# A change to a kernel

A Trainium2 kernel in raw Bass. Each change is traced through the code before it is run; then its result is given, and at the end why.

## The inputs

From the reference program:

~~~python
D_MODEL = 2048
BATCH = 1
SEQ = 256
DEPTH = 1
D_MIX = D_MODEL
DA_WIDTH = D_MIX // 2
DA_HEADS = 8
DA_V_DIM = DA_WIDTH // DA_HEADS
DA_HEAD_DIM = DA_V_DIM // 2
HG_WIDTH = D_MIX - DA_WIDTH
HG_HEADS = 8
HG_V_DIM = HG_WIDTH // HG_HEADS
HG_K_DIM = 128
HG_KEY_WIDTH = HG_HEADS * HG_K_DIM
HG_CHUNK = 64
SPLIT_SIZES = (DA_WIDTH, DA_WIDTH, DA_WIDTH, HG_KEY_WIDTH, HG_KEY_WIDTH, HG_WIDTH, HG_WIDTH)
D_IN = sum(SPLIT_SIZES)
Q_BLOCK = 128
NUM_BUCKETS = 32
MAX_DISTANCE = 128
N_MEM = 256
MEM_HEADS = 4
MEM_HEAD_DIM = D_MODEL // MEM_HEADS
D_FF = 5632
CONV_WIDTH = 3
EPS = 1e-6
CHUNK = 64
HEAD_DIM = 128
D_MIX_2 = D_MODEL
W_A = 6 * HEAD_DIM
W_B = 6 * HEAD_DIM
N_POOL_GROUPS = 4
POOL_WINDOWS = (2, 4, 8, 16)
G_C = HEAD_DIM
W_C = N_POOL_GROUPS * G_C
D_IN_TOT = 3 * W_A + 2 * W_B + W_C
K_SHORT = 3
K_CONFORMER = 31
K_FFN = 3
RMS_EPS = 1e-6
LN_EPS = 1e-5
_drawn_inputs = setup_inputs
def setup_inputs(seed=0):
    out = dict(first_inputs(seed))
    for name, value in second_inputs(seed + 1).items():
        if name != "x":
            out[name + "_2"] = value
    return out
def setup_inputs(seed=0):
    import zlib
    import numpy as np
    out = dict(_drawn_inputs(seed))
    spreads = {}
    factors = {'lam_q1': 8.0,
     'norm_mem_w': 4.077,
     'mem_kv_norm_w': 2.868,
     'conv_b': 3.121,
     'conv_b_bias_2': 6.047,
     'ln_b_bias_2': 8.0,
     'conv_ffn_bias_2': 7.009}
    for name, (base, spread) in spreads.items():
        noise = np.random.default_rng([zlib.crc32(name.encode()), seed]).standard_normal(out[name].shape)
        drawn = base * np.exp(spread * noise) if base else spread * noise
        out[name] = __import__('jax').numpy.asarray(drawn.astype(out[name].dtype))
    for name, factor in factors.items():
        out[name] = (out[name] * factor).astype(out[name].dtype)
    return out
~~~

## The kernel

This version passes the check below. Parts that the changes do not touch are left out, as marked.

~~~python
import concourse.bass as bass
from concourse import mybir
from contextlib import ExitStack, contextmanager
F32 = mybir.dt.float32
F32R = mybir.dt.float32r
U32 = mybir.dt.uint32
ALU = mybir.AluOpType
ACT = mybir.ActivationFunctionType
AX = mybir.AxisListType.X
P = 128
TOK = 256
DM = 2048
KT = DM // P
FF = 5632
FT = FF // P
HEADS = 8
CH = 64
# ... lines 18 to 20 left out
CONF_TAPS = 31
WB = 768
SLOTS = 4
CW = 1024
BANK = 512
# ... lines 26 to 28 left out
BIAS_SCALE = 8.0
# ... lines 30 to 32 left out
UPAD = 2
PPAD = 16
GPAD = CONF_TAPS - 1
# ... lines 36 to 48 left out
    for name, tiles, blocks, kt, token_major, reader in GEMMS:
        g = Gemm()
        g.name, g.tiles, g.blocks, g.kt, g.token_major, g.reader = name, tiles, blocks, kt, token_major, reader
        g.chunks = kt * tiles // 8
        g.first_chunk = chunk
        g.first_block = block
        g.banks = tiles // 2
        g.first_evac = evac[reader]
        g.before = found[GEMMS[len(found) - 1][0]] if found else None
# ... lines 58 to 60 left out
        g.end_chunk = chunk
        g.end_evac = evac[reader]
        found[name] = g
    return found, chunk
STATS = [("da_fm", 0), ("mem_k", 1), ("mem_q", 0), ("up", 1), ("conf", 0), ("up_2", 0), ("up_2", 1), ("down_2", 0)]
STD_END = [2, 4, 5, 6, 8, 9, 10, 11]
def sum_banks(gemms):
    return [3 + 4 * ((gemms[name].first_block + (n not in (3, 5, 6, 7))) % 2) for n, (name, _) in enumerate(STATS)]
# ... lines 69 to 75 stand in the diff
    for name, n, by_dve in GROUPS:
        ready[name], src[name] = r, s
# ... lines 78 to 85 stand in the diff
    ("conv_w", 3 * 2 * FT), ("conv_b", 2 * FT), ("conv_ffn_w_2", 3 * 2 * FT), ("conv_ffn_bias_2", 2 * FT),
    ("conv_a_w_2", 18), ("conv_b_w_2", 6 * CONF_TAPS), ("conv_b_bias_2", 6), ("ln_b_gain_2", 6),
    ("ln_b_bias_2", 6), ("pool_scale_2", 4), ("hg_lb_raw", 16), ("da_subln_w", 1), ("hg_norm_w", 1),
]
PCOL = {}
# ... lines 91 to 102 left out
def spread(ap, n):
    dims = [list(d) for d in ap.ap]
    return bass.AP(ap.tensor, ap.offset, [dims[0], [0, n]] + dims[1:])
# ... lines 106 to 108 left out
LEVELS, CARRY, NHG = 0, 7 * P, 7 * P + TOK
class Steps:
    def __init__(self, eng, sem, count=0):
        self.eng, self.sem, self.n, self.off = eng, sem, count, 0
    def inc(self, ins):
        ins.then_inc(self.sem, 1)
        self.n += 1
        return self.n + self.off
    def wait(self, value=None):
        self.eng.wait_ge(self.sem, self.n + self.off if value is None else value)
# ... lines 119 to 126 left out
def build(nc, A):
    GM, NCHUNK = plan()
    READY, SRC = group_plan()
    SUM_BANK = sum_banks(GM)
    ctx = ExitStack()
    with ctx:
        at = [16512]
# ... lines 134 to 141 left out
        def sem(name):
            return ctx.enter_context(nc.semaphore(name))
        raw = place("raw", [P, SLOTS, CW])
        w_hi = place("w_hi", [P, SLOTS, CW], F32R)
        w_lo = place("w_lo", [P, SLOTS, CW], F32R)
# ... lines 147 to 161 left out
        KB = 1024
# ... lines 163 to 172 left out
        hbuf = inside("hbuf", [P, 4, 2, TOK], 84 * KB)
# ... lines 174 to 176 left out
        bias = inside("bias", [P, HEADS, TOK], 56 * KB)
# ... lines 178 to 206 left out
        y_hi = inside("y_hi", [P, KT, TOK], 0, F32R)
        y_lo = inside("y_lo", [P, KT, TOK], 16 * KB, F32R)
        glu = inside("glu", [P, 6, GPAD + TOK], 32 * KB)
        acc = inside("acc", [P, 6, TOK], 39 * KB)
# ... lines 211 to 213 left out
        ya = inside("ya", [P, 2, TOK], 58 * KB)
# ... lines 215 to 218 left out
        lnz = inside("lnz", [P, 6, TOK], 77 * KB)
        yres = place("yres", [P, KT, 2, TOK], F32, offset=op_at)[:, :, 0]
        ps = ctx.enter_context(nc.psum_tensor("ps", [P, 8, BANK], F32))
        rel_dram = nc.dram_tensor("rel_dram", [HEADS, NREL], F32, kind="Internal").ap()
        def pc(name, i=0, n=1):
            return par[:, PCOL[name] + i:PCOL[name] + i + n]
        def cc(name, i=0, n=P):
            return con[:, CCOL[name] + i:CCOL[name] + i + n]
        ident, ones = cc("ident"), cc("ones")
        raw_loaded = [sem(f"raw_loaded{i}") for i in range(SLOTS)]
        params_loaded, consts_loaded, norm_loaded = sem("params_loaded"), sem("consts_loaded"), sem("norm_loaded")
        small_cleared = sem("small_cleared")
        x_loaded = [sem(f"x_loaded{j}") for j in range(KT // 2)]
        mem_loaded, pool_w_loaded = sem("mem_loaded"), sem("pool_w_loaded")
        table_loaded, rel_stored, rel_loaded = sem("table_loaded"), sem("rel_stored"), sem("rel_loaded")
# ... lines 234 to 240 stand in the diff
        dve_steps, act_steps = sem("dve_steps"), sem("act_steps")
        rel_sum, rel_copied, bias_flipped, bias_made = (sem(n) for n in ("rel_sum", "rel_copied", "bias_flipped", "bias_made"))
        lam_summed, lam_exped, lb_shifted, lb_exped = (sem(n) for n in ("lam_summed", "lam_exped", "lb_shifted", "lb_exped"))
        logits_done, negmax_done, probs_done, attn_done = (sem(n) for n in ("logits_done", "negmax_done", "probs_done", "attn_done"))
        attn_turned, attn_t_done, av_done, da_copied = (sem(n) for n in ("attn_turned", "attn_t_done", "av_done", "da_copied"))
        head_sq, head_mean, head_rstd = sem("head_sq"), sem("head_mean"), sem("head_rstd")
        gate_act, forget_made, log_made, cum_made = (sem(n) for n in ("gate_act", "forget_made", "log_made", "cum_made"))
        cum_exp, kdec_exp, kdec_made = sem("cum_exp"), sem("kdec_exp"), sem("kdec_made")
        kdec_turned, kdec_t_done, diff_made, diff_exp = (sem(n) for n in ("kdec_turned", "kdec_t_done", "diff_made", "diff_exp"))
        level_in, level_mm, level_kept = sem("level_in"), sem("level_mm"), sem("level_kept")
        outer_done, state_made, rec_done, rec_copied = (sem(n) for n in ("outer_done", "state_made", "rec_done", "rec_copied"))
        mlogits_done, mneg_done, mprobs_done, mnormed = (sem(n) for n in ("mlogits_done", "mneg_done", "mprobs_done", "mnormed"))
        mturned, mp_t_done, mpv_done = sem("mturned"), sem("mp_t_done"), sem("mpv_done")
        conv_read, silu_done = sem("conv_read"), sem("silu_done")
        first_kept, up_scaled, tap_made = sem("first_kept"), sem("up_scaled"), sem("tap_made")
# ... lines 256 to 263 stand in the diff
        HOSTS = ("hg_i", 0), ("hg_fm", 0), ("hg_fm", 1), ("hg_fm", 2)
        HOST_PE = [3, 5, 7, 9, 11, 13, 15]
        HOST_EW = [c + 2 for c in HOST_PE]
        def results(parity, i):
            return ps[:, 4 * parity + i].rearrange("p (a t) -> p a t", a=2)
        def run_product(eng, g, split, piece, first=None, extra=None, also=None, slots=None, loops=()):
            base = g.first_chunk // SLOTS
            per = g.chunks // SLOTS
            def one(b, parity):
                static = isinstance(b, int)
                for k in range(SLOTS, g.chunks + SLOTS):
                    if not (g.name == "down_2" and static and b == g.blocks - 1 and k >= g.chunks):
                        split(base + per * b + k // SLOTS, k % SLOTS)
                    if static and b == 0:
                        if first:
                            first(k)
                    else:
                        for i in ([k - SLOTS] if slots is None else slots.get(k, ())):
                            piece(b - 1, i, 1 - parity)
                    if also:
                        also(b, k)
                    if extra and static and b == g.blocks - 1:
                        extra(k)
            one(0, g.first_block % 2)
            last = g.blocks - 1 if extra or also else g.blocks
            pairs = (last - 1) // 2
            if pairs < 2 or also:
                pairs = 0
            if pairs:
                par0 = (g.first_block + 1) % 2
                with eng.Fori(0, pairs) as m:
                    with ExitStack() as inner:
                        for steps, count in loops:
                            inner.enter_context(steps.loop(m, pairs, 2 * count))
                        for d in range(2):
                            one(2 * m + (1 + d), (par0 + d) % 2)
            for b in range(1 + 2 * pairs, g.blocks):
                one(b, (g.first_block + b) % 2)
        def run_halves(eng, g, split, pieces, first, extra=None, loops=()):
# ... lines 303 to 315 left out
            pairs = (g.blocks - 2) // 2 if loops is not None else 0
# ... lines 317 to 332 left out
        def tail(g, piece, at=None):
# ... lines 334 to 338 left out
        def by_slot(fn, k0, pairs):
            def go(k):
                if 0 <= k - k0 < len(pairs):
                    fn(pairs[k - k0])
            return go
        def both(*fns):
            def go(k):
                for fn in fns:
                    fn(k)
            return go
        def at_slot(slot, fn):
            def go(k):
                if k == slot:
                    fn()
            return go
        def host_banks(host):
            return 4 * ((GM[host[0]].first_block + host[1] + 1) % 2)
        def memory_banks(turn):
            return host_banks(("mem_q", 1)) if turn == 0 else host_banks(("mem_o", 0))
        PAIRS_AT_ONCE = {4: (0, 1), 5: (2, 3)}
        MEM_PE = [2, 3, 4, 6, 7, 8, 10]
# ... lines 360 to 366 stand in the diff
            sp.dma_start(raw[:, 0], A["weights"][0]).then_inc(raw_loaded[0], 16)
            sp.dma_start(par[:, norm0], A["params"][:, norm0]).then_inc(norm_loaded, 16)
            for j in range(KT // 2):
                sp.dma_start(x[:, 2 * j:2 * j + 2], A["x"][:, 2 * j:2 * j + 2]).then_inc(x_loaded[j], 16)
                if 0 < j < SLOTS:
                    sp.dma_start(raw[:, j], A["weights"][j]).then_inc(raw_loaded[j], 16)
            def whole_chunks(first, end):
                with sp.Fori(first // SLOTS, end // SLOTS) as i:
                    for s in range(SLOTS):
                        sp.wait_ge(chunk_split, SLOTS * i + s - (SLOTS - 1))
                        sp.dma_start(raw[:, s], A["weights"][SLOTS * i + s]).then_inc(raw_loaded[s], 16)
            columns = A["weights"].rearrange("c p w -> p c w")
            def half_blocks(g):
                with sp.Fori(0, g.blocks // 2) as i:
                    for h in range(2):
                        for c in range(g.chunks):
# ... lines 383 to 385 left out
                            src = two[:, :, h * 512:(h + 1) * 512]
                            dst = raw[:, s].rearrange("p (c w) -> p c w", c=2)
                            sp.wait_ge(chunk_split, g.first_chunk + 2 * g.chunks * i + (n - (SLOTS - 1)))
                            sp.dma_start(dst, src).then_inc(raw_loaded[s], 16)
# ... lines 390 to 396 stand in the diff
        def _(pool):
            pool.wait_ge(x_loaded[1], 16)
            pool.dma_start(relb[0:33, :], A["rel_bias"]).then_inc(table_loaded, 16)
            pool.dma_start(onehot[:, :], A["onehot"]).then_inc(table_loaded, 16)
            pool.dma_start(flip[:, :], A["flip"]).then_inc(table_loaded, 16)
            pool.wait_ge(x_loaded[5], 16)
            rest = slice(PCOL["norm_mix_w"] + KT, NPAR)
            pool.dma_start(par[:, rest], A["params"][:, rest]).then_inc(params_loaded, 16)
            pool.dma_start(con[:, :], A["consts"]).then_inc(consts_loaded, 16)
            pool.dma_start(lam_in[:, :, :], A["lam"].partition_broadcast(P)).then_inc(consts_loaded, 16)
            steps = Steps(pool, pool_steps)
            TT = nc.gpsimd.tensor_tensor
# ... lines 409 to 449 left out
            pool.dma_start(hg_con[:, :], A["hg_consts"]).then_inc(hg_con_loaded, 16)
            pool.wait_ge(level_in, 6)
            pool.dma_start(x[:, :, :], A["x"]).then_inc(x_reloaded, 16)
            pool.wait_ge(operand_ready, READY["mix_h"] + 4)
            pool.dma_start(mem_x[:, :, :], A["mem"]).then_inc(mem_loaded, 16)
            sums(mem_x, once(mem_loaded))
            pool.wait_ge(std_ready, STD_END[1])
            sums(x, of_x(0))
            pool.wait_ge(std_ready, STD_END[2])
            sums(x, of_x(1))
            pool.wait_ge(operand_ready, READY["down"] + FT)
# ... lines 461 to 472 stand in the diff
            pool.wait_ge(std_ready, STD_END[5])
            sums(x, of_x(4))
            pool.wait_ge(operand_ready, READY["down_2"] + FT)
            half_sums(GM["down_2"].first_evac)
            for j in range(8):
                pool.wait_ge(x_updated, 8 * 5 + j + 1)
                pool.dma_start(A["out"][:, 2 * j:2 * j + 2], x[:, 2 * j:2 * j + 2]).then_inc(stored, 16)
            pool.wait_ge(stored, 8 * 16)
        @block.scalar
        def _(act):
            steps = Steps(act, act_steps)
            def split(u, s):
                act.wait_ge(raw_loaded[s], 16 * u + 16)
                if not isinstance(u, int) or u > 0:
                    act.wait_ge(chunk_used, SLOTS * u + (s - SLOTS + 1))
                nc.scalar.activation(w_hi[:, s], raw[:, s], ACT.Copy).then_inc(hi_rounded, 1)
            def read_out(ins):
                ins.then_inc(act_evac, 1)
            def block_done(g, b):
                act.wait_ge(chunk_used, g.first_chunk + g.chunks * b + g.chunks)
            def nothing(b, i, parity):
                pass
            def take_token_major(g, dst, slot):
                def piece(b, i, parity):
# ... lines 497 to 499 left out
                    read_out(nc.scalar.activation(dst(b, i), ps[:, 4 * parity + i], ACT.Copy,
                                                  scale=small[:, 56 + 2 * slot + i // 2:57 + 2 * slot + i // 2]))
                return piece
            def root(n, by_token=False):
# ... lines 504 to 506 left out
                if by_token:
                    nc.scalar.activation(small[:, 56 + 2 * slot:58 + 2 * slot], ps[:, SUM_BANK[n], TOK:TOK + 2], ACT.Sqrt,
                                         scale=1.0 / DM, bias=cc("eps", 0, 1)).then_inc(std_ready, 1)
            def round_pair(j, src, col, ready):
                ready(j)
                for e in range(2):
                    ins = nc.scalar.activation(op_hi[:, 2 * j + e], src[:, 2 * j + e], ACT.Copy, scale=col(2 * j + e))
# ... lines 514 to 648 left out
            def memory_attention(turn, t):
                bank0 = memory_banks(turn)
                if t < 4:
                    item = 4 * turn + t
                    act.wait_ge(mneg_done, item + 1)
                    nc.scalar.activation(mp[:, item % 2], ps[:, bank0, 0:TOK], ACT.Exp, scale=M_SCALE,
                                         bias=small[:, 8 + item % 2:9 + item % 2],
# ... lines 656 to 674 left out
            def feed_forward(g, gd, turn, n, w, bname):
# ... lines 676 to 682 left out
                def taps(b, kind):
# ... lines 684 to 689 left out
                    for t in range(4):
                        ins = nc.scalar.activation(buf[:, t], up[:, t, UPAD:UPAD + TOK], ACT.Identity,
                                                   scale=par[:, bass.ds(PCOL[w] + 4 * FT + kind * FT + t + 4 * b, 1)],
                                                   bias=par[:, bass.ds(PCOL[bname] + kind * FT + t + 4 * b, 1)])
# ... lines 694 to 716 left out
            def two_roots():
                root(4)
                act.wait_ge(second_square, 1)
                nc.scalar.activation(rstd[:, 1], rstd[:, 1], ACT.Sqrt, scale=1.0 / DM, bias=cc("eps", 0, 1)).then_inc(std_ready, 1)
            def conf_gate(b):
                act.wait_ge(dve_evac, GM["conf"].first_evac + 2 * b + 2)
                nc.scalar.activation(ub[:, 1], ub[:, 1], ACT.Sigmoid).then_inc(conf_gated, 1)
            def beside_conf(b, k):
                if (b, k) == (1, 6):
# ... lines 726 to 744 stand in the diff
            def pool_out():
                act.wait_ge(pool_mixed, 1)
                for i in range(4):
                    steps.inc(nc.scalar.activation(pa[:, i, PPAD:PPAD + TOK], ps[:, 3 + 4 * (i // 2), (i % 2) * TOK:(i % 2 + 1) * TOK], ACT.Copy,
                                                   scale=pc("pool_scale_2", i)))
                for j in range(2):
# ... lines 751 to 778 stand in the diff
                        block_done(g, b)
                    read_out(nc.scalar.activation(yres[:, 8 * b + 2 * i:8 * b + 2 * i + 2], results(parity, i), ACT.Copy))
                return piece
            def last_y(g, turn):
                piece, parity = take_y(g), (g.first_block + 1) % 2
                block_done(g, 1)
                for i in range(4):
                    nc.scalar.activation(hbuf[:, i], results(parity, i), ACT.Square).then_inc(y_squared, 1)
                for i in range(4):
# ... lines 788 to 794 stand in the diff
            gate = feed_forward(GM["up_2"], GM["down_2"], 1, 6, "conv_ffn_w_2", "conv_ffn_bias_2")
            run_halves(act, GM["up_2"], split, gate, by_slot(up_2_pair, SLOTS, range(4, 8)))
            run_product(act, GM["down_2"], split, take_y(GM["down_2"]), last_pieces(GM["up_2"], gate), slots=y_slots)
            last_y(GM["down_2"], 1)
        @block.vector
        def _(dve):
            steps = Steps(dve, dve_steps)
            upd = Steps(dve, x_updated)
            STT = nc.vector.scalar_tensor_tensor
            TT = nc.vector.tensor_tensor
            TS = nc.vector.tensor_scalar
            def split(u, s):
                dve.wait_ge(hi_rounded, SLOTS * u + (s + 1))
                TT(w_lo[:, s], raw[:, s], w_hi[:, s].bitcast(F32), ALU.subtract).then_inc(chunk_split, 1)
            def nothing(b, i, parity):
                pass
            def block_done(g, b):
                dve.wait_ge(chunk_used, g.first_chunk + g.chunks * b + g.chunks)
# ... lines 813 to 834 left out
            def rest_of(hi, lo, src, q):
                dve.wait_ge(operand_hi, q + 1)
                TT(lo, src, hi.bitcast(F32), ALU.subtract).then_inc(operand_ready, 1)
            def low_pair(stage, src, col):
                def go(j):
                    dve.wait_ge(operand_hi, READY[stage] + j + 1)
                    for e in range(2):
                        t = 2 * j + e
                        ins = STT(op_lo[:, t], src[:, t], col(t), op_hi[:, t].bitcast(F32), ALU.mult, ALU.subtract)
# ... lines 844 to 1087 left out
            def feed_forward(g, gd, turn, n, w, bname):
# ... lines 1089 to 1100 left out
                def conv(b, kind, tap):
# ... lines 1102 to 1104 left out
                    for t in range(4):
                        if tap == 0:
                            steps.wait(ts[t])
                        ins = STT(buf[:, t], up[:, t, tap:tap + TOK], col(tap, kind, t, b), buf[:, t], ALU.mult, ALU.add)
# ... lines 1109 to 1112 left out
                def product(b):
                    dve.wait_ge(silu_done, turn * g.blocks // 2 + b + 1)
                    dve.wait_ge(conv_read, read0 + 2 * b + 2)
                    TT(cv[:, :], cg[:, :], cv[:, :], ALU.mult).then_inc(operand_src, 4)
# ... lines 1117 to 1143 left out
            def add_two(b, kind, k, parity):
# ... lines 1145 to 1149 left out
                at = 8 * b + 4 * kind + 2 * i
# ... lines 1151 to 1172 left out
            def conf_out(b):
                g = GM["conf"]
                block_done(g, b)
                if b:
                    dve.wait_ge(conf_used, b)
                for i in range(2):
                    scale_out(ub[:, i], (g.first_block + b) % 2, i, 1)
# ... lines 1180 to 1208 stand in the diff
                if (b, k) in CONF_AT:
                    conf_out(b - 1)
                if (b, k - 1) in CONF_AT:
                    conf_glu(b - 1)
                if (b == 1 and k > 9) or (b == 2 and k > 5):
                    some_taps(4)
            run_product(dve, GM["conf"], split, nothing, also=beside_conf,
# ... lines 1216 to 1223 stand in the diff
                steps.inc(TT(pad(dst, n, 0), pad(src, n, 0), pad(src, n, 1 << n), ALU.add))
                steps.wait()
            def pool_means():
                for n in range(4):
# ... lines 1228 to 1231 left out
                for n in range(4):
                    s = (pa if n % 2 == 0 else pb)[:, n, PPAD:PPAD + TOK]
                    ins = TT(s, s, px[:, n, PPAD:PPAD + TOK], ALU.subtract)
                ins.then_inc(pool_made, 1)
            def gated_out(b):
                g = GM["gated"]
                block_done(g, b)
                if b:
                    dve.wait_ge(operand_src, SRC["gated"] + b)
                for i in range(3):
                    scale_out(ua[:, i], (g.first_block + b) % 2, i, 1)
            def gated_conv(b):
                dve.wait_ge(dve_evac, GM["gated"].first_evac + 3 * b + 3)
                t = steps.inc(TT(cvp[:, :, UPAD:UPAD + TOK], ua[:, 1], ua[:, 2], ALU.mult))
# ... lines 1246 to 1252 stand in the diff
                    for e in range(2):
                        steps.wait(ts[e])
                        ts[e] = steps.inc(STT(ya[:, e], cvp[:, e, tap:tap + TOK], pc("conv_a_w_2", 6 * tap + 2 * b + e), ya[:, e], ALU.mult, ALU.add))
# ... lines 1256 to 1262 stand in the diff
                for e in range(2):
                    ins = STT(x[:, 2 * j + e], x[:, 2 * j + e], pc("final_norm_w", 2 * j + e), rstd[:, 0], ALU.mult, ALU.mult)
# ... lines 1265 to 1278 stand in the diff
                        take(GM["pool"], lambda b, i: px[:, 2 * i:2 * i + 2, PPAD:PPAD + TOK], 1)(0, 0, GM["pool"].first_block % 2)
                        take(GM["pool"], lambda b, i: px[:, 2 * i:2 * i + 2, PPAD:PPAD + TOK], 1)(0, 1, GM["pool"].first_block % 2)
                    if k == 5:
                        dve.wait_ge(dve_evac, GM["pool"].end_evac)
# ... lines 1283 to 1290 left out
                if b == 1:
                    if k == 5:
                        gated_conv(0)
                    if k == 6:
                        for j in range(2):
                            rest_of(y_hi[:, 2 * j:2 * j + 2], y_lo[:, 2 * j:2 * j + 2], pa[:, 2 * j:2 * j + 2, PPAD:PPAD + TOK], READY["pool"] + j)
                    if k == 9:
                        gated_low(0)
# ... lines 1299 to 1317 stand in the diff
                    if j >= 4:
                        upd.wait(upd.n - 3)
                    for e in range(2):
                        steps.inc(STT(hbuf[:, j % 4, e], yres[:, 2 * j + e], pc(name, 2 * j + e), rstd[:, 0], ALU.mult, ALU.mult))
                    steps.wait()
                    t = x[:, 2 * j:2 * j + 2]
# ... lines 1324 to 1331 stand in the diff
            for j in range(5):
                if j < 4:
                    add_norm(j)
                if j:
# ... lines 1336 to 1343 left out
                add_norm(j)
        @block.tensor
        def _(pe):
            def mm(out, lhsT, rhs, start, stop):
# ... lines 1348 to 1354 stand in the diff
                            past, pb_ = order[g.first_block + b - 2]
                            pe.wait_ge(evacs[past.reader], past.first_evac + past.banks * (pb_ + 1))
                    else:
                        pe.wait_ge(evacs[g.reader], g.first_evac + g.banks * b - g.banks)
                    for c in range(g.chunks):
                        if at:
                            at(b, c)
                        s = c % SLOTS
# ... lines 1363 to 1369 stand in the diff
                                for half in range(2):
                                    out = ps[:, 4 * parity + 2 * tok + half]
                                    cs = slice(half * BANK, (half + 1) * BANK)
                                    mm(out, hi[:, c, ts], w_hi[:, s, cs], c == 0, False)
                                    mm(out, hi[:, c, ts], w_lo[:, s, cs], False, False)
                                for half in range(2):
                                    out = ps[:, 4 * parity + 2 * tok + half]
                                    cs = slice(half * BANK, (half + 1) * BANK)
                                    last = mm(out, lo[:, c, ts], w_hi[:, s, cs], False, c == g.chunks - 1)
# ... lines 1379 to 1389 stand in the diff
                    one(b, (g.first_block + b) % 2)
                pairs = (g.blocks - peeled) // 2
                if pairs < 2:
                    pairs = 0
# ... lines 1394 to 1399 left out
            def product_halves(g, both, ready, at=None, peeled=2):
                def one(b, parity):
# ... lines 1402 to 1407 left out
                    for c in range(g.chunks):
# ... lines 1409 to 1411 left out
                        pe.wait_ge(chunk_split, g.first_chunk + g.chunks * b + (c + 1))
                        if static and b == 0:
                            pe.wait_ge(operand_ready, ready(2 * c + 1))
                        for j in range(8):
                            k, t = divmod(8 * c + j, 4)
                            cs = slice(j * P, (j + 1) * P)
# ... lines 1418 to 1422 left out
                pairs = (g.blocks - peeled) // 2
# ... lines 1424 to 1427 left out
            def sums(n, by_token=False, weighted=False):
                pe.wait_ge(sums_ready, n + 1)
                bank = SUM_BANK[n]
# ... lines 1431 to 1440 left out
            def beside(n, by_token=False, more=None):
                def at(b, c):
# ... lines 1443 to 1618 left out
            def beside_mem_o(b, c):
                if (b, c) == (0, 0):
                    pe.wait_ge(operand_ready, READY["mem_o"] + 4)
# ... lines 1622 to 1626 left out
            def beside_up(g, n):
                def at(b, c):
# ... lines 1629 to 1635 left out
            product_halves(GM["down"], gu, each("down"), None, 4)
            def pool_mix():
                pe.wait_ge(pool_made, 1)
                pe.wait_ge(pool_w_loaded, 16)
# ... lines 1640 to 1674 stand in the diff
                for e in range(2):
                    mm(ps[:, bank, 0:TOK], ones, sumsq[:, e], e == 0, False)
                for i in range(4):
                    pe.wait_ge(y_squared, 4 * turn + i + 1)
# ... lines 1679 to 1698 left out
def _constants():
# ... lines 1700 to 1705 left out
    levels, half = [], CH // 2
# ... lines 1707 to 1719 left out
def kernel(**inputs):
# ... lines 1721 to 1727 left out
    weights = [_tiles(part(i)) for i in (0, 1, 2, 5, 4, 3, 6)]
# ... lines 1729 to 1733 left out
    conf, pool = 3 * WB, 5 * WB
# ... lines 1735 to 1757 left out
    feed, A = {}, {}
    for n, v in arrays.items():
        feed[f"in_{n}"] = np.ascontiguousarray(v)
        A[n] = nc.dram_tensor(f"in_{n}", v.shape, mybir.dt.from_np(v.dtype), kind="ExternalInput").ap()
# ... lines 1762 to 1766 left out
~~~

## The check

Each version is built for the chip and then run in the instruction-level simulator with its race detector on. The run must end, and the outputs must be finite and agree with the reference within bounds. A version can fail by a data race, a semaphore race, a deadlock, NaN or inf, wrong values, a read of memory that it has not written, or a refusal by the build. The simulator fills memory that was never written with NaN and refuses most reads of bytes that still belong to an earlier tile. The race detector takes semaphore waits and drains, with what follows from them, as order. Queue order serves between TensorE's matmuls and transposes, except in the row-tile case below; on another engine it does not order a compute instruction's write after an earlier compute instruction's read, whatever the distance. It also counts as data races, when nothing orders them, two engines on one PSUM bank and 32-partition quadrant, reads included; two matmuls from different row tiles of one tiling mode into one bank and quadrant; and two Pool instructions in which different Q7 cores both read or both write the same 16 partitions, the cores being counted from each operand's start partition. A wait on an engine's compute instruction covers its earlier compute instructions. Most reads of SBUF or PSUM bytes last written under another tensor's name are refused, padding included.

## Change 1, to the kernel above

~~~diff
--- before.py
+++ after.py
@@ -69,7 +69,7 @@
 GROUPS = [
     ("in", 8, False), ("mix_a", 4, True), ("mix_h", 4, True), ("mem", 8, False), ("mem_q", 8, False),
     ("mem_o", 8, False), ("up", 8, False), ("down", FT, True), ("in_2", 8, False),
-    ("pool", 2, False), ("gated", 1, True), ("conf", 3, False), ("gated_on", 2, True), ("up_2", 8, False), ("down_2", FT, True),
+    ("pool", 2, False), ("gated", 3, True), ("conf", 3, False), ("up_2", 8, False), ("down_2", FT, True),
 ]
 def group_plan():
     ready, src, r, s = {}, {}, 0, 0
@@ -78,8 +78,7 @@
         r += n
         s += n if by_dve else 0
     return ready, src
-def gated_group(of, b):
-    return of["gated"] if b == 0 else of["gated_on"] + b - 1
+OUT_2_ROWS = [0, 1, 2, 3, 10, 11, 12, 13, 14, 15, 4, 5, 6, 7, 8, 9]
 PARAMS = [
     ("norm_mix_w", KT), ("norm_mem_w", KT), ("mem_kv_norm_w", KT), ("norm_ffn_w", KT), ("final_norm_w", KT),
     ("norm_mix_pre_2", KT), ("norm_mix_post_2", KT), ("norm_ffn_pre_2", KT), ("norm_ffn_post_2", KT),
@@ -234,7 +233,7 @@
         hi_rounded, chunk_split, chunk_used = sem("hi_rounded"), sem("chunk_split"), sem("chunk_used")
         act_evac, dve_evac, x_updated = sem("act_evac"), sem("dve_evac"), sem("x_updated")
         hg_con_loaded, pool_steps, sums_ready = sem("hg_con_loaded"), sem("pool_steps"), sem("sums_ready")
-        w_pair_made, taps_shared, y_squared, y_sq_used = (sem(n) for n in ("w_pair_made", "taps_shared", "y_squared", "y_sq_used"))
+        w_pair_made, first_taps, y_squared, y_sq_used = (sem(n) for n in ("w_pair_made", "first_taps", "y_squared", "y_sq_used"))
         root_ready, sum_done, second_square, conf_gated = (sem(n) for n in ("root_ready", "sum_done", "second_square", "conf_gated"))
         operand_src, operand_hi, operand_ready = sem("operand_src"), sem("operand_hi"), sem("operand_ready")
         std_ready = sem("std_ready")
@@ -256,8 +255,7 @@
         conf_used, pool_made, pool_mixed = (sem(n) for n in ("conf_used", "pool_made", "pool_mixed"))
         ln_src, ln_mean, ln_centred, ln_sq, ln_var, ln_std, ln_scaled, ln_read = (
             sem(n) for n in ("ln_src", "ln_mean", "ln_centred", "ln_sq", "ln_var", "ln_std", "ln_scaled", "ln_read"))
-        shared_ready, stored = sem("shared_ready"), sem("stored")
-        shared_added, kk_ready, x_reloaded = sem("shared_added"), sem("kk_ready"), sem("x_reloaded")
+        stored, kk_ready, x_reloaded = sem("stored"), sem("kk_ready"), sem("x_reloaded")
         block = ctx.enter_context(nc.Block())
         def attention_steps(slots):
             return {k: t for t, k in enumerate(slots)}
@@ -360,7 +358,8 @@
         MEM_EW = [4, 5, 6, 8, 9, 10, 12]
         M_SCALE = float(MHT * P) ** -0.5
         CONF_AT = ((1, 8), (2, 4))
-        LN_BANKS = (3, 7)
+        LN_BANK = 3 + 4 * ((GM["out_2"].first_block + 1) % 2)
+        LN_MEAN, LN_VAR = slice(0, TOK), slice(TOK, 2 * TOK)
         @block.sync
         def _(sp):
             norm0 = slice(PCOL["norm_mix_w"], PCOL["norm_mix_w"] + KT)
@@ -390,7 +389,12 @@
             whole_chunks(SLOTS, GM["up"].first_chunk)
             half_blocks(GM["up"])
             half_blocks(GM["down"])
-            whole_chunks(GM["down"].end_chunk, GM["up_2"].first_chunk)
+            whole_chunks(GM["down"].end_chunk, GM["out_2"].first_chunk)
+            for b in range(2):
+                for c, row in enumerate(OUT_2_ROWS):
+                    n = GM["out_2"].first_chunk + KT * b + c
+                    sp.wait_ge(chunk_split, n - (SLOTS - 1))
+                    sp.dma_start(raw[:, n % SLOTS], A["weights"][GM["out_2"].first_chunk + KT * b + row]).then_inc(raw_loaded[n % SLOTS], 16)
             half_blocks(GM["up_2"])
             whole_chunks(GM["up_2"].end_chunk, NCHUNK)
         @block.gpsimd
@@ -461,12 +465,6 @@
             sums(x, of_x(2), weighted=True)
             pool.wait_ge(chunk_used, GM["down"].end_chunk)
             pool.dma_start(pw[:, :, :], A["pool_w"]).then_inc(pool_w_loaded, 16)
-            pool.wait_ge(taps_shared, 2)
-            for tap in range(1, CONF_TAPS):
-                pool.wait_ge(shared_ready, tap)
-                if tap > 1:
-                    pool.wait_ge(shared_added, tap - 1)
-                TT(acc[:, 4:6], acc[:, 4:6], hbuf[:, tap % 4], ALU.add).then_inc(shared_added, 1)
             pool.wait_ge(std_ready, STD_END[4])
             half_sums = lambda first: sums(yres, lambda j: pool.wait_ge(act_evac, first + j + 1), 4)
             half_sums(GM["out_2"].first_evac)
@@ -726,19 +724,14 @@
                     two_roots()
                 if (b, k) in CONF_AT:
                     conf_gate(b - 1)
+                if (b, k - 2) in CONF_AT:
+                    first_tap(b - 1)
+            def first_tap(pair):
+                act.wait_ge(conf_used, pair + 1)
+                for i in (2 * pair, 2 * pair + 1):
+                    nc.scalar.activation(acc[:, i], glu[:, i, 0:TOK], ACT.Identity, scale=pc("conv_b_w_2", i), bias=pc("conv_b_bias_2", i)).then_inc(first_taps, 1)
             run_product(act, GM["conf"], split, nothing, by_slot(in_2_pair, SLOTS + 1, range(6, 8)), also=beside_conf)
-            shared = list(range(1, CONF_TAPS))
-            def shared_taps(n):
-                for tap in shared[:n]:
-                    if tap == 1:
-                        act.wait_ge(conf_used, 3)
-                    if tap > 4:
-                        act.wait_ge(shared_added, tap - 4)
-                    for e in range(2):
-                        ins = nc.scalar.activation(hbuf[:, tap % 4, e], glu[:, 4 + e, tap:tap + TOK], ACT.Copy, scale=pc("conv_b_w_2", 6 * tap + 4 + e))
-                    ins.then_inc(shared_ready, 1)
-                del shared[:n]
-            run_product(act, GM["pool"], split, nothing, both(at_slot(SLOTS, lambda: conf_gate(2)), lambda k: shared_taps(2) if k > 6 else None))
+            run_product(act, GM["pool"], split, nothing, both(at_slot(SLOTS, lambda: conf_gate(2)), at_slot(SLOTS + 2, lambda: first_tap(2))))
             def gated_hi(b):
                 act.wait_ge(operand_src, SRC["gated"] + b + 1)
                 nc.scalar.activation(y_hi[:, 10 + 2 * b:12 + 2 * b], ya[:, :, :], ACT.Copy).then_inc(operand_hi, 1)
@@ -751,28 +744,27 @@
                     steps.wait(steps.n - 2 + 2 * j)
                     nc.scalar.activation(y_hi[:, 2 * j:2 * j + 2], pa[:, 2 * j:2 * j + 2, PPAD:PPAD + TOK], ACT.Copy).then_inc(operand_hi, 1)
             def beside_gated(b, k):
-                shared_taps(2)
                 if (b, k) == (1, 5):
                     pool_out()
                 if (b, k) == (1, 8):
                     gated_hi(0)
-                if (b, k) == (2, 9):
-                    act.wait_ge(ln_centred, 1)
-                    nc.scalar.activation(lnz[:, :, :], acc[:, :, :], ACT.Square).then_inc(ln_sq, 1)
-                if (b, k) == (2, 11):
-                    act.wait_ge(ln_var, 1)
-                    nc.scalar.activation(hbuf[:, 0, 1], ps[:, LN_BANKS[1], 0:TOK], ACT.Sqrt, scale=1.0 / WB, bias=cc("eps", 1, 1)).then_inc(ln_std, 1)
-                if (b, k) == (2, 13):
-                    act.wait_ge(ln_scaled, 1)
-                    for i in range(6):
-                        steps.inc(nc.scalar.activation(lnz[:, i], acc[:, i], ACT.Silu, scale=pc("ln_b_gain_2", i), bias=pc("ln_b_bias_2", i)))
-                if (b, k) == (2, 14):
-                    for j in range(3):
-                        steps.wait(steps.n - 4 + 2 * j)
-                        nc.scalar.activation(y_hi[:, 4 + 2 * j:6 + 2 * j], lnz[:, 2 * j:2 * j + 2], ACT.Copy).then_inc(operand_hi, 1)
-                if (b, k) == (2, 15):
+                if (b, k) == (2, 7):
                     gated_hi(1)
             run_product(act, GM["gated"], split, nothing, also=beside_gated)
+            def ln_square():
+                for j in range(3):
+                    act.wait_ge(ln_centred, j + 1)
+                    nc.scalar.activation(lnz[:, 2 * j:2 * j + 2], acc[:, 2 * j:2 * j + 2], ACT.Square).then_inc(ln_sq, 1)
+            def ln_root():
+                act.wait_ge(ln_var, 1)
+                nc.scalar.activation(hbuf[:, 0, 1], ps[:, LN_BANK, LN_VAR], ACT.Sqrt, scale=1.0 / WB, bias=cc("eps", 1, 1)).then_inc(ln_std, 1)
+            def ln_silu():
+                for j in range(3):
+                    act.wait_ge(ln_scaled, j + 1)
+                    for i in (2 * j, 2 * j + 1):
+                        steps.inc(nc.scalar.activation(lnz[:, i], acc[:, i], ACT.Silu, scale=pc("ln_b_gain_2", i), bias=pc("ln_b_bias_2", i)))
+                    steps.wait()
+                    nc.scalar.activation(y_hi[:, 4 + 2 * j:6 + 2 * j], lnz[:, 2 * j:2 * j + 2], ACT.Copy).then_inc(operand_hi, 1)
             def take_y(g):
                 def piece(b, i, parity):
                     if i == 0:
@@ -788,7 +780,8 @@
                     piece(1, i, parity)
                 root(5 + 2 * turn)
             y_slots = {SLOTS + i: (i,) for i in range(4)}
-            run_product(act, GM["out_2"], split, take_y(GM["out_2"]), at_slot(6, lambda: gated_hi(2)), slots=y_slots)
+            run_product(act, GM["out_2"], split, take_y(GM["out_2"]),
+                        both(at_slot(6, lambda: gated_hi(2)), at_slot(10, ln_square), at_slot(11, ln_root), at_slot(12, ln_silu)), slots=y_slots)
             last_y(GM["out_2"], 0)
             for j in range(4):
                 up_2_pair(j)
@@ -1180,29 +1173,20 @@
             def conf_glu(b):
                 dve.wait_ge(conf_gated, b + 1)
                 TT(glu[:, 2 * b:2 * b + 2, GPAD:GPAD + TOK], ub[:, 0], ub[:, 1], ALU.mult).then_inc(conf_used, 1)
-            def tap_of(tap, i):
-                w = pc("conv_b_w_2", 6 * tap + i)
-                if tap == 0:
-                    return TS(acc[:, i], glu[:, i, 0:TOK], w, pc("conv_b_bias_2", i), ALU.mult, ALU.add)
-                return STT(acc[:, i], glu[:, i, tap:tap + TOK], w, acc[:, i], ALU.mult, ALU.add)
-            todo = [(pair, tap, 2 * pair + e) for pair in range(2) for tap in range(CONF_TAPS) for e in range(2)]
+            todo = [(pair, tap, 2 * pair + e) for pair in range(3) for tap in range(1, CONF_TAPS) for e in range(2)]
             tap_done = {}
             def some_taps(n):
                 for pair, tap, i in todo[:n]:
-                    if tap == 0:
-                        dve.wait_ge(conf_used, pair + 1)
+                    if tap == 1:
+                        dve.wait_ge(first_taps, i + 1)
                     else:
                         steps.wait(tap_done[i])
-                    ins = tap_of(tap, i)
+                    ins = STT(acc[:, i], glu[:, i, tap:tap + TOK], pc("conv_b_w_2", 6 * tap + i), acc[:, i], ALU.mult, ALU.add)
                     if tap < CONF_TAPS - 1:
                         tap_done[i] = steps.inc(ins)
                     else:
                         ins.then_inc(ln_src, 1)
                 del todo[:n]
-            def share_taps():
-                dve.wait_ge(conf_used, 3)
-                for i in (4, 5):
-                    tap_of(0, i).then_inc(taps_shared, 1)
             def beside_conf(b, k):
                 if (b, k) == (1, 6):
                     two_roots()
@@ -1216,8 +1200,8 @@
                         first=both(last_pieces(GM["down"], add_two), by_slot(in_2_pair, SLOTS + 1, range(6, 8)),
                                    at_slot(10, margins)))
             run_product(dve, GM["pool"], split, nothing,
-                        both(at_slot(SLOTS, lambda: conf_out(2)), at_slot(SLOTS + 1, lambda: conf_glu(2)), at_slot(SLOTS + 2, share_taps),
-                             lambda k: some_taps(4) if k > 6 else None))
+                        both(at_slot(SLOTS, lambda: conf_out(2)), at_slot(SLOTS + 1, lambda: conf_glu(2)),
+                             lambda k: some_taps(4) if k > 5 else None))
             pad = lambda buf, lo, back: buf[:, lo:4, PPAD - back:PPAD - back + TOK]
             def window_sums(n):
                 src, dst = (px, pa, pb, pa)[n], (pa, pb, pa, pb)[n]
@@ -1246,7 +1230,7 @@
                 steps.wait(t)
                 ts = []
                 if b:
-                    dve.wait_ge(operand_ready, gated_group(READY, b - 1) + 1)
+                    dve.wait_ge(operand_ready, READY["gated"] + b)
                 for e in range(2):
                     ts.append(steps.inc(TS(ya[:, e], cvp[:, e, 2:2 + TOK], pc("conv_a_w_2", 12 + 2 * b + e), None, ALU.mult)))
                 for tap in (1, 0):
@@ -1256,7 +1240,7 @@
                 steps.wait()
                 TT(ya[:, :, :], ya[:, :, :], ua[:, 0], ALU.mult).then_inc(operand_src, 1)
             def gated_low(b):
-                rest_of(y_hi[:, 10 + 2 * b:12 + 2 * b], y_lo[:, 10 + 2 * b:12 + 2 * b], ya[:, :, :], gated_group(READY, b))
+                rest_of(y_hi[:, 10 + 2 * b:12 + 2 * b], y_lo[:, 10 + 2 * b:12 + 2 * b], ya[:, :, :], READY["gated"] + b)
             def final_norm_pair(j):
                 if j == 0:
                     dve.wait_ge(operand_ready, READY["in_2"] + 8)
@@ -1265,14 +1249,20 @@
                 upd.inc(ins)
             def ln_centre():
                 dve.wait_ge(ln_mean, 1)
-                steps.inc(TS(hbuf[:, 0, 0], ps[:, LN_BANKS[0], 0:TOK], 1.0 / WB, None, ALU.mult))
-                steps.wait()
-                TT(acc[:, :, :], acc[:, :, :], spread(hbuf[:, 0, 0], 6), ALU.subtract).then_inc(ln_centred, 1)
+                for j in range(3):
+                    t = acc[:, 2 * j:2 * j + 2]
+                    STT(t, spread(ps[:, LN_BANK, LN_MEAN], 2), -1.0 / WB, t, ALU.mult, ALU.add).then_inc(ln_centred, 1)
             def ln_scale():
                 dve.wait_ge(ln_std, 1)
                 steps.inc(nc.vector.reciprocal(hbuf[:, 0, 1], hbuf[:, 0, 1]))
                 steps.wait()
-                TT(acc[:, :, :], acc[:, :, :], spread(hbuf[:, 0, 1], 6), ALU.mult).then_inc(ln_scaled, 1)
+                for j in range(3):
+                    t = acc[:, 2 * j:2 * j + 2]
+                    dve.wait_ge(ln_sq, j + 1)
+                    TT(t, t, spread(hbuf[:, 0, 1], 2), ALU.mult).then_inc(ln_scaled, 1)
+            def ln_low():
+                for j in range(3):
+                    rest_of(y_hi[:, 4 + 2 * j:6 + 2 * j], y_lo[:, 4 + 2 * j:6 + 2 * j], lnz[:, 2 * j:2 * j + 2], READY["conf"] + j)
             def beside_gated(b, k):
                 if b == 0:
                     if k == 4:
@@ -1299,19 +1289,12 @@
                     if k > 6:
                         some_taps(4)
                 if b == 2:
-                    if k < 7:
-                        some_taps(3)
-                    if k == 7:
-                        some_taps(len(todo))
+                    if k == 5:
+                        gated_conv(1)
                     if k == 8:
-                        ln_centre()
-                    if k == 9:
-                        gated_conv(1)
-                    if k == 12:
-                        ln_scale()
-                    if k == 15:
-                        for j in range(3):
-                            rest_of(y_hi[:, 4 + 2 * j:6 + 2 * j], y_lo[:, 4 + 2 * j:6 + 2 * j], lnz[:, 2 * j:2 * j + 2], READY["conf"] + j)
+                        gated_low(1)
+                    if k > 5:
+                        some_taps(4)
             run_product(dve, GM["gated"], split, nothing, also=beside_gated)
             def y_to_x(name):
                 def go(j):
@@ -1324,8 +1307,10 @@
                     upd.inc(TT(t, hbuf[:, j % 4], t, ALU.add))
                 return go
             run_product(dve, GM["out_2"], split, nothing,
-                        both(at_slot(SLOTS, lambda: gated_out(2)), at_slot(SLOTS, lambda: gated_low(1)), at_slot(SLOTS + 1, lambda: gated_conv(2)), at_slot(SLOTS + 3, lambda: gated_low(2)),
-                             by_slot(final_norm_pair, 9, range(8))))
+                        both(at_slot(SLOTS, lambda: gated_out(2)), at_slot(SLOTS + 1, lambda: gated_conv(2)), at_slot(SLOTS + 3, lambda: gated_low(2)),
+                             lambda k: some_taps(4) if k < 10 else None, at_slot(10, ln_centre), at_slot(12, ln_scale), at_slot(13, ln_low),
+                             by_slot(final_norm_pair, 12, range(8))))
+            assert not todo
             add_norm = y_to_x("norm_mix_post_2")
             upd.wait()
             inverse_root(5)
@@ -1348,7 +1333,7 @@
                 return nc.tensor.matmul(out, lhsT, rhs, start=start, stop=stop, skip_group_check=True)
             evacs = {"act": act_evac, "dve": dve_evac, "x": x_updated}
             order = [(g, b) for g in GM.values() for b in range(g.blocks)]
-            def product(g, hi, lo, ready, at=None):
+            def product(g, hi, lo, ready, at=None, rows=None):
                 def one(b, parity):
                     if isinstance(b, int):
                         if g.first_block + b >= 2:
@@ -1363,7 +1348,7 @@
                         pe.wait_ge(chunk_split, g.first_chunk + g.chunks * b + (c + 1))
                         if isinstance(b, int) and b == 0:
                             last_k = min(g.kt - 1, (8 * c + 7) // g.tiles)
-                            pe.wait_ge(operand_ready, ready(last_k))
+                            pe.wait_ge(operand_ready, ready(rows[last_k] if rows else last_k))
                         if g.token_major:
                             for tok in range(2):
                                 ts = slice(tok * P, (tok + 1) * P)
@@ -1379,11 +1364,13 @@
                         else:
                             for j in range(8):
                                 k, t = divmod(8 * c + j, g.tiles)
+                                first_row, last_row = k == 0, k == g.kt - 1
+                                k = rows[k] if rows else k
                                 out = ps[:, 4 * parity + t // 2, (t % 2) * TOK:(t % 2 + 1) * TOK]
                                 cs = slice(j * P, (j + 1) * P)
-                                mm(out, w_hi[:, s, cs], hi[:, k], k == 0 and t % 2 == 0, False)
+                                mm(out, w_hi[:, s, cs], hi[:, k], first_row and t % 2 == 0, False)
                                 mm(out, w_hi[:, s, cs], lo[:, k], False, False)
-                                last = mm(out, w_lo[:, s, cs], hi[:, k], False, k == g.kt - 1)
+                                last = mm(out, w_lo[:, s, cs], hi[:, k], False, last_row)
                         last.then_inc(chunk_used, 1)
                 peeled = min(2, g.blocks)
                 for b in range(peeled):
@@ -1640,35 +1627,38 @@
                 for n in range(4):
                     last = mm(ps[:, 3 + 4 * (n // 2), (n % 2) * TOK:(n % 2 + 1) * TOK], pw[:, n], (pa if n % 2 == 0 else pb)[:, n, PPAD:PPAD + TOK], True, True)
                 last.then_inc(pool_mixed, 1)
-            def ln_sums(src, bank, done):
-                for i in range(6):
-                    last = mm(ps[:, bank, 0:TOK], ones, src[:, i], i == 0, i == 5)
-                last.then_inc(done, 1)
+            def ln_sums(src, half, pairs, done):
+                for j in pairs:
+                    pe.wait_ge(*((ln_src, 2 * j + 2) if src is acc else (ln_sq, j + 1)))
+                    for i in (2 * j, 2 * j + 1):
+                        last = mm(ps[:, LN_BANK, half], ones, src[:, i], i == 0, i == 5)
+                    if j == 2:
+                        last.then_inc(done, 1)
             def beside_conf(b, c):
                 if (b, c) == (1, 4):
                     sums(4, weighted=True)
             def beside_gated(b, c):
                 if (b, c) == (1, 1):
                     pool_mix()
-                if (b, c) == (2, 6):
+            def beside_out_2(b, c):
+                if (b, c) == (0, 6):
                     pe.wait_ge(operand_hi, READY["pool"] + 2)
-                    pe.wait_ge(ln_src, 4)
-                    pe.wait_ge(shared_added, CONF_TAPS - 1)
-                    ln_sums(acc, LN_BANKS[0], ln_mean)
-                if (b, c) == (2, 9):
-                    pe.wait_ge(ln_sq, 1)
-                    ln_sums(lnz, LN_BANKS[1], ln_var)
-            def beside_out_2(b, c):
-                if (b, c) == (0, 0):
-                    pe.wait_ge(ln_scaled, 1)
+                    ln_sums(acc, LN_MEAN, (0, 1), ln_mean)
+                if (b, c) == (0, 8):
+                    ln_sums(acc, LN_MEAN, (2,), ln_mean)
+                if (b, c) == (0, 9):
+                    ln_sums(lnz, LN_VAR, (0, 1, 2), ln_var)
+                if (b, c) == (1, 0):
+                    pe.wait_ge(ln_std, 1)
+                    pe.wait_ge(ln_centred, 3)
             product(GM["conf"], op_hi, op_lo, halves("in_2"), beside_conf)
             product(GM["pool"], op_hi, op_lo, halves("in_2"))
             product(GM["gated"], op_hi, op_lo, halves("in_2"), beside_gated)
             def mixed(k):
                 if k < 4:
                     return READY["pool"] + k // 2 + 1
-                return READY["conf"] + (k - 4) // 2 + 1 if k < 10 else gated_group(READY, (k - 10) // 2) + 1 if k >= 12 else READY["conf"] + 3
-            product(GM["out_2"], y_hi, y_lo, mixed, beside_out_2)
+                return READY["conf"] + (k - 4) // 2 + 1 if k < 10 else READY["gated"] + (k - 10) // 2 + 1
+            product(GM["out_2"], y_hi, y_lo, mixed, beside_out_2, OUT_2_ROWS)
             def last_sums(n, turn):
                 pe.wait_ge(sums_ready, n + 1)
                 bank = SUM_BANK[n]
~~~

### Trace

1. Hunks in order.
- `GROUPS`: "gated" grows from 1 to 3, "gated_on" goes; `READY`, `SRC` totals unchanged. `OUT_2_ROWS` replaces `gated_group`.
- Semaphores: `first_taps` added; `taps_shared`, `shared_ready`, `shared_added` removed.
- `LN_BANK` is one bank, split into `LN_MEAN` (0:256) and `LN_VAR` (256:512).
- SP loads the out_2 chunks in `OUT_2_ROWS` order.
- Pool loses the shared tap adds.
- ACT: `first_tap` writes `acc`; `ln_square`, `ln_root`, `ln_silu` move to out_2 slots 10, 11, 12; `gated_hi(1)` to (2,7).
- DVE: `todo` covers 3 pairs, taps 1..30; `ln_centre` reads PSUM directly; `ln_scale`, `ln_low` per pair; new slots; `assert not todo`.
- PE: `rows` in `product`; `ln_sums` per pair in `beside_out_2`; `mixed`.

2. Does `todo` empty? It holds 3·30·2 = 180 entries. With kt = 16 and chunks = 2·tiles: "conf" and "pool" read banks i = 0,1 (tiles 4, 8 chunks, k = 4..11); "gated" reads 3 banks (12 chunks, k = 4..15); out_2 has 16 chunks.
- conf: b=1, k=10,11 gives 8; b=2, k=6..11 gives 24.
- pool: k=6..11 gives 24.
- gated b=1: k=7..15 gives 36 (the `k > 6` lines follow the b == 1 block); b=2: k=6..15 gives 40.
- out_2: k=4..9 gives 24.
The sum is 156; the b=0 part of `beside_gated` must give 24, and those lines are left out. Cross-check with the old code: 124 entries, 8+24+20+X+36+9 = 97+X before `some_taps(len(todo))`; X = 24 leaves 3, consistent. With X = 24 the last tap falls at out_2 k=9, before `ln_centre` at k=10. X is not printed, so no finding.

3. `first_tap`. `(b, k - 2) in CONF_AT` fires at (1,10) and (2,6). ACT waits `conf_used >= 1`; DVE `conf_glu(0)` runs at (1,9), after `conf_gated` from ACT (1,8). DVE's first tap, at (1,10), waits `first_taps >= 1`, and ACT reaches that point after its own split of slot 10. No cycle. Pair 2: `conf_glu(2)` at pool k=5, `first_tap(2)` at pool k=6. The margin `glu[:, i, 0:30]` comes from `margins` on DVE at conf slot 10 of block 0, earlier than `conf_glu`, so the wait on `conf_used` covers it. `dve.wait_ge(first_taps, i + 1)` orders tap 1 after ACT's write of `acc[:, i]` and, transitively, after the `glu` write.

4. Operand counts. ACT raises `operand_hi` in the order pool ×2 (1,5), gated 0 (1,8), gated 1 (2,7), gated 2 (out_2 k=6), conf ×3 (k=12). DVE raises `operand_ready` at (1,6), (1,9), (2,8), out_2 k=7, k=13. Both match the new `GROUPS`. `gated_conv(1)` waits `READY["gated"] + 1`, met by `gated_low(0)`, which frees `ya`. The place of `gated_out(1)` is left out.

5. Row order. Chunk c holds row `OUT_2_ROWS[c]`; with tiles 8, `k = c`, and `hi[:, rows[k]]` matches. `first_row` and `last_row` follow c. `mixed(10)` = gated+1 at c=4, `mixed(14)` = gated+3 at c=8, `mixed(4)` = conf+1 at c=10. SP's `n % SLOTS` agrees with `c % SLOTS`, since `first_chunk` is a multiple of 4.

6. Deadlock in out_2 block 0? Split k needs PE chunk k−4 used. PE at c=8 needs `ln_src >= 6`, from DVE taps at k=9, which need chunk 5: done. PE at c=9 needs `ln_sq`, from ACT k=10 (split needs chunk 6) after DVE `ln_centre` k=10, which needs `ln_mean` from c=8. ACT `ln_root` at k=11 needs `ln_var` from c=9. DVE k=12 needs ACT split 12 (chunk 8, after `ln_root`); then `ln_scale`, ACT `ln_silu` at k=12, DVE `ln_low` at k=13 needs chunk 9 and ACT split 13, which follows `ln_silu`. PE c=10 then proceeds. The chain has no cycle.

7. Engines on `LN_BANK`. It is bank 3 or 7 of the parity opposite to out_2 block 0, the parity of gated block 2, whose results use banks 0..2 of that group.
- `pool_mix` used banks 3 and 7; `pe.wait_ge(operand_hi, READY["pool"] + 2)` covers `pool_out`'s reads.
- PE writes the mean at c=6, 8; DVE reads after `ln_mean`.
- PE variance pair j waits `ln_sq >= j + 1`. For j=0 that follows `ln_centred >= 1` only. DVE's STT for j=1 and j=2 still read `ps[:, LN_BANK, LN_MEAN]`. Does anything earlier on PE cover `ln_centred >= 3`? Before the `at(0, 9)` call PE has waited `chunk_split` for chunk 8 (DVE split at k=8) and `operand_ready` gated+3 (DVE k=7); both precede `ln_centre` at k=10. The wait `pe.wait_ge(ln_centred, 3)` stands only at (1,0). So the matmuls i=0,1 into `LN_VAR` are ordered after STT j=0 alone, and unordered with STT j=1 and j=2, which read the same bank on all four quadrants. Pair j=1 likewise is unordered with STT j=2.
- The Trainium skill, PSUM — Partial Sum Buffer, states that a TensorE write and a VectorE read of one bank and quadrant collide even at disjoint columns. The old code kept mean and variance in banks 3 and 7 and read the mean once. The check counts such a pair as a data race.

8. Accumulation bits. The variance's `i == 0` start clears the bits of the whole bank, but the mean group closed at c=8 and the data stay. Between c=6 and c=8 no other start touches that bank. Values hold.

9. ACT `ln_root` reads the bank after `ln_var`, which follows `ln_sq >= 3`, thus `ln_centred >= 3`; ordered against DVE. Block 1 overwrites the bank after `ln_std` and `ln_centred >= 3`.

10. SBUF neighbours. `ln_scale` writes `acc` after `ln_sq >= j + 1`, which covers ACT's read; PE's read of `acc` is covered by `ln_mean`. `ln_silu` rewrites `lnz` after `ln_scaled`, which follows `ln_std`, `ln_var` and PE's reads. `ln_centre` reads `acc` written by the last taps, ordered through `ln_src` and `ln_mean`. The STT has one PSUM tensor input, legal on DVE. The removed `pe.wait_ge(ln_scaled, 1)` guarded banks that block 0 no longer shares with the norm.

11. Weighing. The assert of step 2 is evaluated at build and would come first, but the printed counts fit 24 unseen taps and show no fault. The unordered pair of step 7 exists on every schedule: PE's variance write into `LN_BANK` against DVE's second and third mean reads. The forecast is a PSUM bank conflict reported as a data race in out_2 block 0.

Verdict before the run: it fails with a data race (chance of passing: 6 in 100).

### Result

The version failed with a data race.

~~~text
PsumBankConflict: PSUM bank conflict (core 0): PE WRITE(ps) and the earlier DVE READ(ps) both use PSUM bank 7, partitions 0-31, and nothing orders them: the earlier instruction is DVE instruction #1532 and engine PE is only synchronized with DVE instructions through #1530.
Prior Instruction I-6669 : DVE TensorScalarPtr out=[dt.float32@acc_103_set+1024:[[1536, 128], [1, 512]]] in=[dt.float32@ps_set+3584:[[4096, 128], [0, 2], [1, 256]], -0.0013020833333333333, dt.float32@acc_103_set+1024:[[1536, 128], [1, 512]]] op0=AluOpType.mult reverse0=False op1=AluOpType.add reverse1=False apply_transpose=False is_tensor_scalar_addr=False is_scalar_tensor_tensor=True is_tensor_tensor_scan=False negate_second_output=False  update:S[ln_centred]++1
Current Instruction I-18528 :  PE Matmult wait:S[ln_sq]>=1 out=[dt.float32@ps_set+3840:[[4096, 128], [1, 256]]] in=[dt.float32@lnz_112_set:[[1536, 128], [1, 256]], dt.float32@con_55_set+128:[[322, 128], [1, 128]]] start_tensor_calc=True stop_tensor_calc=False tile_size=(128, 128) tile_position=(0, 0) 
~~~

## Trying a fix

Step 7 found it. The write at `ps_set+3840` is the first `LN_VAR` matmul, after `ln_sq` >= 1. The read at `ps_set+3584` with `acc_103_set+1024` is the j=2 STT, DVE #1532; PE is synchronized only through #1530, the j=0 STT. PE needs `ln_centred` >= 3 first.

~~~diff
--- before.py
+++ after.py
@@ -1648,4 +1648,5 @@
                     ln_sums(acc, LN_MEAN, (2,), ln_mean)
                 if (b, c) == (0, 9):
+                    pe.wait_ge(ln_centred, 3)
                     ln_sums(lnz, LN_VAR, (0, 1, 2), ln_var)
                 if (b, c) == (1, 0):
~~~

All three reads of `LN_MEAN` now come before every write to `LN_VAR`. The wait closes no cycle: DVE reaches `ln_centre` at k=10, which needs `ln_mean` from c=8 and the split of slot 10, for which ACT needs chunk 6 only. No count changes. `ln_root` and block 1 are already ordered by `ln_var`, `ln_std` and `ln_centred`. The risk left is a later fault in out_2, such as SBUF reuse in left-out lines, that the first stop hid. Chance of passing: 88 in 100.

The patched version passed the check.

The run confirms that the added wait closes the reported conflict and that no later fault stops the check; the patched version was not run on a chip. The patch cures the fault and keeps the shared bank. It gives up the overlap of the first variance matmuls with the later centring reads, which the bank does not allow. `act.wait_ge(ln_centred, 3)` ahead of the squares in `ln_square` would also do.

## Why change 1 failed

The rule is the check's: two engines on one PSUM bank and quadrant need an order, reads included. The Trainium skill, PSUM — Partial Sum Buffer, agrees that disjoint columns still collide. Before the change the mean and variance lay in banks 3 and 7, and ACT squared only after all centring. On a chip, an overlap would raise `PSUM_COLLISION` and could give the centring reads wrong means, as that page states; not run.

The trace in hindsight. The forecast was right, and step 7 decided it; what it says of the order holds. Step 2 rested on left-out lines for the 24 taps in block 0 of `beside_gated`, step 3 on the unprinted body of `margins`, step 4 on the unseen place of `gated_out(1)`. The build passed `assert not todo`, so the unseen taps number at least 24. The message settles "bank 3 or 7" as 7. The patched version adds one wait and passes, so the simulator found no further fault in what steps 3 to 6 and 8 to 10 cover.

To carry over. When two results are packed into one PSUM bank on the same quadrants, the second computed from the readings of the first, and their consumers are split into per-piece steps, check that the first matmul into the second half is ordered after the last read of the first half by each other engine, by its own wait or through a chain of waits, and not only after its own piece's input.
